# A change to a kernel

A Trainium2 kernel in Tile for eight cores. Each change is traced through the code before it is run; then its result is given, and at the end why.

## The inputs

From the reference program:

~~~python
D_MODEL = 2048
BATCH = 1
SEQ = 256
DEPTH = 1
CHUNK = 64
Q_BLOCK = 128
MEM_LEN = 256
EPS = 1e-6
CONV_WIDTH = 1024
SHORT_CONV_K = 3
DIFF_HEADS = 8
DIFF_QK_DIM = 64
DIFF_V_DIM = 2 * DIFF_QK_DIM
DIFF_QK_WIDTH = DIFF_HEADS * 2 * DIFF_QK_DIM
DIFF_WIDTH = DIFF_HEADS * DIFF_V_DIM
CROSS_HEADS = 4
CROSS_HEAD_DIM = 256
CROSS_WIDTH = CROSS_HEADS * CROSS_HEAD_DIM
N_BRANCH = 3
D_FF = 5632
FFN_CONV_K = 3
IN_SPLITS = (CONV_WIDTH, CONV_WIDTH, CONV_WIDTH, DIFF_QK_WIDTH, DIFF_QK_WIDTH, DIFF_WIDTH, CROSS_WIDTH)
IN_WIDTH = sum(IN_SPLITS)
IN_OFFSETS = tuple(int(o) for o in np.cumsum(IN_SPLITS)[:-1])
kernel_name = "hybrid_gated_conv_diffattn_memxattn_block"
_drawn_inputs = setup_float32
def setup_float32(seed: int = 0) -> dict:
    key = jax.random.key(0)
    ks = jax.random.split(key, 26)
    def nrm(k, shape, scale):
        return jax.random.normal(k, shape, jnp.float32) * scale
    def gain(k, shape):
        return 1.0 + 0.05 * jax.random.normal(k, shape, jnp.float32)
    L, D = DEPTH, D_MODEL
    return {
        "x": nrm(ks[0], (BATCH, SEQ, D), 1.0),
        "mem": nrm(ks[1], (BATCH, MEM_LEN, D), 1.0),
        "g_mix_pre": gain(ks[2], (L, D)),
        "w_in": nrm(ks[3], (L, D, IN_WIDTH), D ** -0.5),
        "w_gate": nrm(ks[4], (L, D, N_BRANCH * D), D ** -0.5),
        "b_gate": nrm(ks[5], (L, N_BRANCH * D), 0.02),
        "conv_w": nrm(ks[6], (L, SHORT_CONV_K, CONV_WIDTH), SHORT_CONV_K ** -0.5),
        "w_conv_out": nrm(ks[7], (L, CONV_WIDTH, D), CONV_WIDTH ** -0.5),
        "lambda_q1": nrm(ks[8], (L, DIFF_QK_DIM), 0.1),
        "lambda_k1": nrm(ks[9], (L, DIFF_QK_DIM), 0.1),
        "lambda_q2": nrm(ks[10], (L, DIFF_QK_DIM), 0.1),
        "lambda_k2": nrm(ks[11], (L, DIFF_QK_DIM), 0.1),
        "g_diff_sub": gain(ks[12], (L, DIFF_V_DIM)),
        "w_diff_out": nrm(ks[13], (L, DIFF_WIDTH, D), DIFF_WIDTH ** -0.5),
        "g_mem": gain(ks[14], (L, D)),
        "w_mem_kv": nrm(ks[15], (L, D, 2 * CROSS_WIDTH), D ** -0.5),
        "w_cross_out": nrm(ks[16], (L, CROSS_WIDTH, D), CROSS_WIDTH ** -0.5),
        "w_o": nrm(ks[17], (L, D, D), D ** -0.5),
        "g_mix_post": gain(ks[18], (L, D)),
        "g_ffn_pre": gain(ks[19], (L, D)),
        "w_up": nrm(ks[20], (L, D, 2 * D_FF), D ** -0.5),
        "ffn_conv_w": nrm(ks[21], (L, FFN_CONV_K, 2 * D_FF), FFN_CONV_K ** -0.5),
        "w_down": nrm(ks[22], (L, D_FF, D), D_FF ** -0.5),
        "g_ffn_post": gain(ks[23], (L, D)),
    }
def setup_float32(seed=0):
    import zlib
    import numpy as np
    out = dict(_drawn_inputs(seed))
    spreads = {}
    factors = {'b_gate': 8.0, 'lambda_k1': 8.0, 'lambda_q2': 8.0, 'g_mem': 8.0}
    for name, (base, spread) in spreads.items():
        noise = np.random.default_rng([zlib.crc32(name.encode()), seed]).standard_normal(out[name].shape)
        drawn = base * np.exp(spread * noise) if base else spread * noise
        out[name] = __import__('jax').numpy.asarray(drawn.astype(out[name].dtype))
    for name, factor in factors.items():
        out[name] = (out[name] * factor).astype(out[name].dtype)
    return out
def setup_inputs():
    return {k: jnp.asarray(v).astype(jnp.bfloat16) for k, v in setup_float32(0).items()}
~~~

## The kernel

This version passes the check below.

~~~python
from contextlib import ExitStack
from concourse import bass, mybir
from concourse.libnrt import PhysicalAddress, get_dma_mask_from_physical, logical_to_physical_core_id
from concourse.masks import make_identity
BF = mybir.dt.bfloat16
F32 = mybir.dt.float32
ACT = mybir.ActivationFunctionType
ALU = mybir.AluOpType
AX = mybir.AxisListType
GROUPS = [list(range(8))]
EPS = 1e-6
def input_shard_spec():
    ax = ("core_a", "core_b", "hbm")
    return {
        "conv_w": (None, None, ax),
        "w_conv_out": (None, None, ax),
        "w_diff_out": (None, None, ax),
        "w_cross_out": (None, None, ax),
        "w_o": (None, None, ax),
        "w_down": (None, None, ax),
        "g_ffn_post": (None, ax),
    }
def kernel(tc, ins, outs):
    nc = tc.nc
    V, S, G, T, SY = nc.vector, nc.scalar, nc.gpsimd, nc.tensor, nc.sync
    es = ExitStack()
    es.enter_context(tc.manual_schedule(engines={mybir.EngineType.PE, mybir.EngineType.DVE, mybir.EngineType.Activation, mybir.EngineType.Pool}))
    P = es.enter_context(tc.tile_pool(name="persist", bufs=1))
    PS = es.enter_context(tc.tile_pool(name="ps", bufs=8, space=bass.MemoryType.PSUM))
    def psum(dtype=F32):
        n = 512 if dtype == F32 else 1024
        return PS.tile([128, n], dtype, tag="ps", name="ps")
    def tt(out, a, b, op, eng=None):
        return (eng or V).tensor_tensor(out=out, in0=a, in1=b, op=op)
    def ts(out, a, s1, s2, op0, op1=None):
        if op1 is None:
            return V.tensor_scalar(out=out, in0=a, scalar1=s1, scalar2=None, op0=op0)
        return V.tensor_scalar(out=out, in0=a, scalar1=s1, scalar2=s2, op0=op0, op1=op1)
    def stt(out, a, s, b, op0, op1):
        return V.scalar_tensor_tensor(out=out, in0=a, scalar=s, in1=b, op0=op0, op1=op1)
    def act(out, a, f, **kw):
        return S.activation(out=out, in_=a, func=f, **kw)
    pid = SY.partition_id()
    pair_col = pid * 128 + (pid % 2) * 896
    GX = P.tile([128, 40, 256], BF, name="GX")
    Gt = GX[:, 0:24, :].rearrange("p (b r) f -> p b r f", b=3)
    Mt = GX[:, 24:40, :].rearrange("p (r h) (j f) -> p r h j f", h=2, j=2)
    G01 = GX[:, 0:32, :].rearrange("p (g h r) (c f) -> p g h r c f", g=2, h=2, c=2)
    G4 = GX[:, 32:40, :].rearrange("p a b -> p (a b)").rearrange("p (h r f) -> p h r f", h=2, r=8)
    def ga(b, r, h):
        return G4[:, h, r, :] if b == 4 else G01[:, b // 2, h, r, b % 2, :]
    Zt = P.tile([128, 8, 2, 2, 128], BF, name="Zt")
    Sx = P.tile([128, 2, 256], F32, name="Sx")
    STG = P.tile([128, 2, 8, 1], F32, name="STG")
    STB = P.tile([128, 8, 4], F32, name="STB")
    w_out = [P.tile([128, 8, 256], BF, name=f"wout{i}") for i in range(3)]
    w_o = P.tile([128, 16, 256], BF, name="wo")
    w_up = [P.tile([128, 8, 1408], BF, name="wup0"), None]
    xg2 = P.tile([128, 16, 256], BF, name="xg2")
    PT = P.tile([128, 128], F32, name="PT")
    PRa = P.tile([16, 128], BF, name="PRa")
    PRm = P.tile([32, 128], BF, name="PRm")
    PRb = P.tile([64, 128], BF, name="PRb")
    idb = P.tile([128, 128], BF, name="idb")
    idf = P.tile([128, 128], F32, name="idf")
    onesf = P.tile([128, 128], F32, name="onesf")
    onesb = P.tile([128, 128], BF, name="onesb")
    rbc = P.tile([128, 256], F32, name="rbc")
    rA = P.tile([128, 2, 128], BF, name="rA")
    r2 = P.tile([128, 2, 128], F32, name="r2")
    rT = P.tile([128, 2], F32, name="rT")
    half = P.tile([128, 8], F32, name="halfc")
    xoT = P.tile([128, 2, 256], BF, name="xoT")
    xo = P.tile([128, 2, 256], BF, name="xo")
    gpost = P.tile([128, 256], BF, name="gpost")
    gates = P.tile([128, 6, 256], BF, name="gates")
    mT = P.tile([128, 2, 2, 128], BF, name="mT")
    zb = P.tile([128, 2, 2, 128], BF, name="zb")
    lam4 = P.tile([128, 4, 64], BF, name="lam4")
    qz = P.tile([128, 2, 256], BF, name="qz")
    kT = P.tile([128, 256], BF, name="kT")
    XV = P.tile([128, 256], BF, name="XV")
    xq = P.tile([128, 256], BF, name="xq")
    kc = P.tile([128, 256], BF, name="kc")
    XM = P.tile([128, 256], BF, name="XM")
    ccn = P.tile([128, 256], BF, name="ccn")
    cvn = P.tile([128, 256], BF, name="cvn")
    ecm = tc.tile_pool(name="early", bufs=1)
    E = ecm.__enter__()
    w_pr = [E.tile([128, 16, 256], BF, name=f"wpr{i}") for i in range(3)]
    w_cb = E.tile([128, 16, 128], BF, name="wcb")
    R = [E.tile([128, 2, 256], BF, name=f"rp{i}") for i in range(4)]
    w_g = [E.tile([128, 16, 256], BF, name=f"wg{i}") for i in range(3)]
    xt = E.tile([128, 2, 2048], BF, tag="xt", name="xt")
    xg = E.tile([128, 16, 256], BF, name="xg")
    memT = E.tile([128, 16, 256], BF, name="memT")
    xv = ins["x"][0].rearrange("(t p) d -> p t d", p=128)
    inflight = []
    params = []
    win = [6.0]
    SYNC = mybir.DependencyInfo(mybir.DependencyClass.Sync, mybir.DependencyReason.DATA)
    def wload(out, in_, cost):
        ins_ = SY.dma_start(out=out, in_=in_)
        tot = cost
        for prev, c in reversed(inflight):
            if tot + c > win[0]:
                tc.add_manual_dep(ins_.ins, prev, SYNC, reason="bounded prefetch")
                break
            tot += c
        inflight.append((ins_.ins.name, cost))
        for _ in range(2):
            if params:
                params.pop(0)()
    def load_x(eng, t, lo, hi):
        eng.dma_start(out=xt[:, t, lo:hi], in_=xv[:, t, lo:hi])
    def load_row(eng, dst, n):
        eng.dma_start(out=dst, in_=ins[n][0].rearrange("(a b) -> a b", b=128))
    def load_pair(i):
        src_, off = ((ins["w_in"], 3072), (ins["w_in"], 5120), (ins["w_mem_kv"], 0), (ins["w_in"], 1024))[i]
        src = src_[0].rearrange("(k p) c -> p k c", p=128)[:, :, bass.ds(pair_col + off, 256)]
        for q in range(2):
            wload(w_pr[i][:, q * 8:q * 8 + 8], src[:, q * 8:q * 8 + 8], 1.58)
    def load_cb():
        src = ins["w_in"][0].rearrange("(k p) c -> p k c", p=128)[:, :, bass.ds(pid * 128, 128)]
        for q in range(2):
            wload(w_cb[:, q * 8:q * 8 + 8], src[:, q * 8:q * 8 + 8], 1.46)
    def load_gate(i):
        src = ins["w_gate"][0].rearrange("(k p) c -> p k c", p=128)[:, :, bass.ds(pid * 256 + i * 2048, 256)]
        for q in range(2):
            wload(w_g[i][:, q * 8:q * 8 + 8], src[:, q * 8:q * 8 + 8], 1.58)
    R_MIX, R_MEM, R_FFN, R_BG, R_CW, R_SUB, R_GO, R_FG, R_FV, R_FH, R_GF = 0, 16, 32, 64, 70, 73, 74, 76, 91, 106, 109
    load_x(SY, 0, 0, 512)
    load_x(S, 1, 0, 512)
    load_row(SY, PRa[:], "g_mix_pre")
    load_x(S, 1, 512, 1024)
    load_x(SY, 0, 512, 1024)
    load_x(S, 1, 1024, 2048)
    load_x(SY, 0, 1024, 2048)
    make_identity(nc, idb[:])
    V.memset(PRb[:], 0.0)
    V.memset(onesf[:], 1.0)
    make_identity(nc, idf[:])
    G.memset(half[:], -0.5)
    V.memset(onesb[:], 1.0)
    V.memset(qz[64:128, 0, :], 0.0)
    V.memset(qz[0:64, 1, :], 0.0)
    B0 = 64
    fcw = ins["ffn_conv_w"][0].rearrange("t (h c) -> t h c", h=2)
    def prow(r, n, src):
        SY.dma_start(out=PRb[r - B0:r - B0 + n, :], in_=src)
    def fold(src):
        return src.rearrange("(a b) -> a b", b=128)
    mem = E.tile([128, 2, 2048], BF, name="mem")
    w_pr.append(E.tile([128, 16, 256], BF, tag="xt", name="wpr3"))
    mv_ = ins["mem"][0].rearrange("(t p) d -> p t d", p=128)
    load_pair(0)
    load_row(SY, PRm[0:16], "g_mem")
    load_row(SY, PRm[16:32], "g_ffn_pre")
    win[0] = 4.2
    load_gate(0)
    for i, n in enumerate(("lambda_q1", "lambda_k1", "lambda_q2", "lambda_k2")):
        SY.dma_start(out=lam4[:, i, :], in_=ins[n][0].partition_broadcast(128))
    for t in range(2):
        wload(mem[:, t, :], mv_[:, t, :], 1.57)
    params += [lambda i=i: prow(R_BG + 2 * i, 2, fold(ins["b_gate"][0][bass.ds(pid * 256 + i * 2048, 256)])) for i in range(3)]
    params.append(lambda: prow(R_SUB, 1, ins["g_diff_sub"][:, :]))
    params.append(lambda: prow(R_CW, 3, ins["conv_w"][0]))
    params.append(lambda: prow(R_GO, 2, fold(ins["g_mix_post"][0][bass.ds(pid * 256, 256)])))
    params.append(lambda: prow(R_GF, 2, fold(ins["g_ffn_pre"][0][bass.ds(pid * 256, 256)])))
    for r, h in ((R_FG, 0), (R_FV, 1)):
        for t in range(3):
            params.append(lambda r=r, h=h, t=t: prow(r + 5 * t, 5, fold(fcw[t, h, bass.ds(pid * 704, 640)])))
    for h in range(2):
        params.append(lambda h=h: SY.dma_start(out=PRb[R_FH - B0:R_FH - B0 + 3, h * 64:h * 64 + 64], in_=fcw[:, h, bass.ds(pid * 704 + 640, 64)]))
    load_pair(1)
    load_pair(2)
    load_pair(3)
    load_cb()
    load_gate(1)
    SY.dma_start(out=xo[:], in_=xv[:, :, bass.ds(pid * 256, 256)])
    load_gate(2)
    for i, n in ((1, "w_diff_out"), (2, "w_cross_out"), (0, "w_conv_out")):
        wload(w_out[i][:], ins[n][0].rearrange("(k p) c -> p k c", p=128), 1.58)
    wov = ins["w_o"][0].rearrange("(k p) c -> p k c", p=128)
    win[0] = 3.6
    for q in range(2):
        wload(w_o[:, q * 8:q * 8 + 8], wov[:, q * 8:q * 8 + 8], 1.58)
    SY.dma_start(out=gpost[:], in_=ins["g_ffn_post"][0].partition_broadcast(128))
    upv = ins["w_up"][0].rearrange("(k p) c -> p k c", p=128)
    def load_up(kk):
        ks = slice(kk * 4, kk * 4 + 4)
        kl = slice(kk % 2 * 4, kk % 2 * 4 + 4)
        for q in range(2):
            kq, sq = slice(kl.start + 2 * q, kl.start + 2 * q + 2), slice(ks.start + 2 * q, ks.start + 2 * q + 2)
            for lo, n, off, c in ((0, 704, 0, 1.08), (768, 640, 5632, 0.98)):
                wload(w_up[kk // 2][:, kq, lo:lo + n], upv[:, sq, bass.ds(pid * 704 + off, n)], c)
        wload(w_up[kk // 2][:, kl, 704:768], upv[:, ks, bass.ds(pid * 704 + 5632 + 640, 64)], 0.37)
    win[0] = 3.6
    load_up(0)
    load_up(1)
    c1cm = tc.collective(replica_groups=GROUPS, sems=14, shared_outs=[GX[:], Zt[:], Sx[:], STG[:], STB[:], qz[:], kT[:], XV[:], xq[:], kc[:], XM[:], ccn[:], cvn[:]])
    c1 = c1cm.__enter__()
    def send(cc, sem, pieces, to=range(8)):
        n_eng = 16 // len(to)
        for arm in tc.SwitchCoreId([mybir.EngineType.Pool], n=256):
            me = arm.logical % 8
            base = arm.logical - me
            phys = [logical_to_physical_core_id(base + r, arm.node_id_4 & 1, trn_type="TRN2") for r in range(8)]
            taken, tr = 0, []
            reach = {d: get_dma_mask_from_physical(phys[me], phys[d]) for d in (me ^ t for t in to)}
            for d in sorted(reach, key=lambda d: bin(reach[d]).count("1")):
                free = reach[d] & ~taken
                mask = sum(1 << e for e in [e for e in range(16) if free >> e & 1][:n_eng])
                taken |= mask
                pa = PhysicalAddress.from_phys(phys[d])
                mine = [(src, bass.Dst(dst, rid=pa.rid, pnc=pa.pnc, write_sem=cc.sems[sem].sem)) for src, dst in pieces(me, d)]
                if len(mine) == 1:
                    tr.append(bass.RemoteDMATransfer(dma_engine_mask=mask, srcs=[mine[0][0]], dsts=[mine[0][1]], alu_op=0))
                else:
                    tr.append(bass.RemoteDMATransfer(dma_engine_mask=mask, pieces=[([bass.Src(s_)], [d_]) for s_, d_ in mine], alu_op=0))
            cc.remote_dma_fused(tr)
        return 16
    def allgather(cc, dst, src, sem, acq):
        inc = send(cc, sem, lambda me, d: [(src, dst(me))])
        cc.wait_inc(cc.sems[sem], inc, acquire=[acq])
    def col(r):
        return PT[:, r:r + 1]
    def stats(src, name):
        ss = E.tile([128, 2, 2], F32, name=f"ss{name}")
        def part(h, eng):
            for t in range(2):
                junk = E.tile([128, 1024], BF, tag=f"junk{eng}", name="junk")
                v = src[:, t, h * 1024:(h + 1) * 1024]
                if eng == 0:
                    act(junk[:], v, ACT.Square, accum_out=ss[:, t, h:h + 1])
                else:
                    V.scalar_tensor_tensor(out=junk[:], in0=v, scalar=1.0, in1=v, op0=ALU.mult, op1=ALU.mult, accum_out=ss[:, t, h:h + 1])
        def fin(rc):
            s1 = E.tile([128, 2], F32, name=f"s1{name}")
            ms = P.tile([128, 2], F32, name=f"ms{name}")
            tt(s1[:], ss[:, :, 0], ss[:, :, 1], ALU.add)
            ts(ms[:], s1[:], 1.0 / 2048, EPS, ALU.mult, ALU.add)
            tt(rc, ms[:], half[:, 0:2], ALU.pow, eng=G)
            return ms
        return part, fin
    def bcast(dst, c, n):
        dg = E.tile([128, 2, 128], F32, tag="diag", name="diag")
        for t in range(2):
            ts(dg[:, t, :], idf[:], c[:, t:t + 1], None, ALU.mult)
        p = psum()
        for t in range(2):
            T.matmul(p[:, t * 128:(t + 1) * 128], lhsT=onesf[:], rhs=dg[:, t, :], start=True, stop=True)
        act(dst, p[:, 0:256], ACT.Copy)
    def transpose_in(src, dst, grow, k4, dve):
        p = psum(BF)
        for j in range(4):
            k = k4 * 4 + j
            for t in range(2):
                T.transpose(p[:, j * 256 + t * 128:j * 256 + t * 128 + 128], src[:, t, k * 128:(k + 1) * 128], idb[:])
        for j in range(4):
            k = k4 * 4 + j
            pj = p[:, j * 256:(j + 1) * 256]
            if dve:
                ts(dst[:, k, :], pj, col(grow + k), None, ALU.mult)
            else:
                act(dst[:, k, :], pj, ACT.Copy, scale=col(grow + k))
        return p
    def proj(w, src, p, cols=slice(0, 128)):
        for k in range(16):
            T.matmul(p, lhsT=w[:, k, cols], rhs=src[:, k, :], start=(k == 0), stop=(k == 15))
    S.preload_act_table(ACT.Exp)
    warm = psum()
    for _ in range(24):
        T.matmul(warm[:, 0:128], lhsT=idb[:], rhs=idb[:], start=True, stop=True)
    ptp = psum(BF)
    T.transpose(ptp[:, 0:16], PRa[:], idb[0:16, 0:16])
    V.tensor_copy(out=PT[:, 0:16], in_=ptp[:, 0:16])
    xpart, xfin = stats(xt, "x")
    pxt = [transpose_in(xt, xg, R_MIX, k4, k4 % 2 == 0) for k4 in range(2)]
    xpart(0, 0)
    pxt += [transpose_in(xt, xg, R_MIX, k4, k4 % 2 == 0) for k4 in range(2, 4)]
    xpart(1, 1)
    msx = xfin(rT[:])
    def evac2(k4):
        for j in range(4):
            k = k4 * 4 + j
            if k4 % 2 == 0:
                ts(xg2[:, k, :], pxt[k4][:, j * 256:(j + 1) * 256], col(R_FFN + k), None, ALU.mult)
            else:
                act(xg2[:, k, :], pxt[k4][:, j * 256:(j + 1) * 256], ACT.Copy, scale=col(R_FFN + k))
    vv = E.tile([128, 2, 128], BF, name="vv")
    pd = E.tile([128, 2, 2, 256], BF, name="pd")
    G.memset(pd[:], 0.0)
    def pair_mm(i, src):
        ps2 = psum()
        for c in range(2):
            proj(w_pr[i], src, ps2[:, c * 256:(c + 1) * 256], slice(c * 128, c * 128 + 128))
        return ps2
    def pair_send(i, ps2, rb, dsts, acq):
        tt(R[i][:], ps2[:].rearrange("p (c f) -> p c f", c=2), rb[:].unsqueeze(1).broadcast_to([128, 2, 256]), ALU.mult)
        inc = send(c1, 10 + i, lambda me, d: dsts(me % 2, R[i][:, d % 2]), to=[0, 1])
        c1.wait_inc(c1.sems[10 + i], inc, acquire=acq)
    pp = pair_mm(0, xg)
    bcast(rbc[:], rT, "r")
    ptp = psum(BF)
    T.transpose(ptp[:, 0:32], PRm[:], idb[0:32, 0:32])
    pair_send(0, pp, rbc, lambda kind, r: [(r[0:64], qz[0:64, 0]), (r[64:128], qz[64:128, 1])] if kind == 0 else [(r, kT[:])], [qz[:], kT[:]])
    V.tensor_copy(out=PT[:, 16:48], in_=ptp[:, 0:32])
    for k4 in range(4):
        evac2(k4)
    hb = P.tile([128, 6], F32, name="hb")
    ggo = P.tile([128, 2], F32, name="ggo")
    go5 = P.tile([128, 2], F32, name="go5")
    def gate_mm(b, q, ps2):
        for j in range(2):
            for k in range(q * 8, q * 8 + 8):
                T.matmul(ps2[:, j * 256:(j + 1) * 256], lhsT=w_g[b][:, k, j * 128:(j + 1) * 128], rhs=xg[:, k, :],
                         start=(k == 0 and j == 0), stop=(k == 15), skip_group_check=True)
    def gate_ev(b, ps2):
        for j in range(2):
            gt = E.tile([128, 256], F32, tag="gt", bufs=2, name="gt")
            tt(gt[:], ps2[:, j * 256:(j + 1) * 256], rbc[:], ALU.mult)
            act(gates[:, b * 2 + j, :], gt[:], ACT.Tanh, scale=0.5, bias=hb[:, b * 2 + j:b * 2 + j + 1])
    pg0 = psum()
    gate_mm(0, 0, pg0)
    gate_mm(0, 1, pg0)
    mpart, mfin = stats(mem, "m")
    mpart(1, 0)
    mpart(0, 1)
    rM = E.tile([128, 2], F32, name="rM")
    rmb = E.tile([128, 256], F32, name="rmb")
    mfin(rM[:])
    pscore = []
    for t2 in range(2):
        nk = 128 * (t2 + 1)
        p = psum()
        pv = p.rearrange("p (c k) -> p c k", c=2)
        for c2_ in range(2):
            T.matmul(pv[:, c2_, 0:nk], lhsT=qz[:, c2_, t2 * 128:(t2 + 1) * 128], rhs=kT[:, 0:nk], start=True, stop=True)
        pscore.append(pv)
    lp = E.tile([128, 2, 64], F32, name="lp")
    ls = E.tile([128, 2], F32, name="ls")
    le = E.tile([128, 2], F32, name="le")
    nlam = E.tile([128, 1], F32, name="nlam")
    mx = E.tile([128, 2, 2], F32, name="mx")
    nb = E.tile([128, 2, 2], F32, name="nb")
    sm = E.tile([128, 2, 2], F32, name="sm")
    rs = E.tile([128, 2, 2], F32, name="rs")
    aa = E.tile([128, 2, 256], BF, name="aa")
    aT = E.tile([128, 2, 256], BF, name="aT")
    for t in range(2):
        nk = 128 * (t + 1)
        pv = pscore[t]
        for hh in range(2):
            n = nk - 64 + 64 * hh
            hs = slice(hh * 64, hh * 64 + 64)
            V.tensor_reduce(out=mx[hs, t, :], in_=pv[hs, :, 0:n], axis=AX.X, op=ALU.max)
        ts(nb[:, t, :], mx[:, t, :], -0.125, None, ALU.mult)
        for hh in range(2):
            n = nk - 64 + 64 * hh
            hs = slice(hh * 64, hh * 64 + 64)
            for c in range(2):
                act(pd[hs, t, c, 0:n], pv[hs, c, 0:n], ACT.Exp, scale=0.125, bias=nb[hs, t, c:c + 1], accum_out=sm[hs, t, c:c + 1])
    for k4 in (0, 1, 2, 3):
        transpose_in(mem, memT, R_MEM, k4, k4 != 3)
    dgm = E.tile([128, 2, 128], F32, tag="diag", name="dgm")
    for t in range(2):
        ts(dgm[:, t, :], idf[:], rM[:, t:t + 1], None, ALU.mult)
    pp = pair_mm(1, xg)
    pair_send(1, pp, rbc, lambda kind, r: [(r, XV[:] if kind == 0 else xq[:])], [XV[:], xq[:]])
    for i in range(2):
        tt(lp[:, i, :], lam4[:, 2 * i, :], lam4[:, 2 * i + 1, :], ALU.mult)
    V.tensor_reduce(out=ls[:], in_=lp[:], axis=AX.X, op=ALU.add)
    act(le[:], ls[:], ACT.Exp)
    tt(nlam[:], le[:, 1:2], le[:, 0:1], ALU.subtract)
    ts(nlam[:], nlam[:], -0.2, None, ALU.add)
    for t in range(2):
        nk = 128 * (t + 1)
        V.reciprocal(out=rs[:, t, :], in_=sm[:, t, :])
        tt(rs[:, t, 1:2], rs[:, t, 1:2], nlam[:], ALU.mult)
        ta = E.tile([128, 256], F32, tag="gt", bufs=2, name="ta")
        ts(ta[:, 0:nk], pd[:, t, 1, 0:nk], rs[:, t, 1:2], None, ALU.mult)
        stt(aa[:, t, 0:nk], pd[:, t, 0, 0:nk], rs[:, t, 0:1], ta[:, 0:nk], ALU.mult, ALU.add)
    vc = E.tile([128, 2, 128], BF, name="vc")
    def token_major(dst, src):
        p = psum(BF)
        for t in range(2):
            T.transpose(p[:, t * 128:(t + 1) * 128], src[:, t * 128:(t + 1) * 128], idb[:])
        act(dst.rearrange("p a b -> p (a b)"), p[:, 0:256], ACT.Copy)
    so = E.tile([128, 2], F32, name="so")
    ro = E.tile([128, 2], F32, name="ro")
    jk = E.tile([128, 128], BF, name="jk")
    on = E.tile([128, 2, 128], BF, name="on")
    pm = psum()
    proj(w_pr[2], memT, pm[:, 0:256], slice(0, 128))
    pq = psum()
    for t in range(2):
        T.matmul(pq[:, t * 128:(t + 1) * 128], lhsT=onesf[:], rhs=dgm[:, t, :], start=True, stop=True)
    act(rmb[:], pq[:, 0:256], ACT.Copy)
    proj(w_pr[2], memT, pm[:, 256:512], slice(128, 256))
    pair_send(2, pm, rmb, lambda kind, r: [(r, kc[:] if kind == 0 else XM[:])], [kc[:], XM[:]])
    p2 = psum(BF)
    T.transpose(p2[:, 0:128], aa[:, 0, 0:128], idb[:])
    for kb in range(2):
        T.transpose(p2[:, 128 + kb * 128:256 + kb * 128], aa[:, 1, kb * 128:(kb + 1) * 128], idb[:])
    V.tensor_copy(out=aT[:, 0, :], in_=p2[:, 0:256])
    V.tensor_copy(out=aT[:, 1, 128:256], in_=p2[:, 256:384])
    ptp = psum(BF)
    T.transpose(ptp[:, 0:64], PRb[:], idb[0:64, 0:64])
    V.tensor_copy(out=PT[:, 64:128], in_=ptp[:, 0:64])
    ts(hb[:], PT[:, R_BG:R_BG + 6], 0.5, None, ALU.mult)
    ts(go5[:], PT[:, R_GO:R_GO + 2], 0.5, None, ALU.mult)
    tt(ggo[:], go5[:], PT[:, R_GF:R_GF + 2], ALU.mult)
    gate_ev(0, pg0)
    token_major(vv, XV)
    pp = psum()
    proj(w_pr[3], xg, pp[:, 0:256], slice(0, 128))
    pso = psum()
    for t in range(2):
        for kb in range(t + 1):
            T.matmul(pso[:, t * 128:(t + 1) * 128], lhsT=aT[:, kb, t * 128:(t + 1) * 128], rhs=vv[:, kb, :], start=(kb == 0), stop=(kb == t))
    for t in range(2):
        act(jk[:], pso[:, t * 128:(t + 1) * 128], ACT.Square, accum_out=so[:, t:t + 1])
    ts(so[:], so[:], 1.0 / 128, EPS, ALU.mult, ALU.add)
    tt(ro[:], so[:], half[:, 0:2], ALU.pow, eng=G)
    for t in range(2):
        ts(on[:, t, :], pso[:, t * 128:(t + 1) * 128], ro[:, t:t + 1], 0.8, ALU.mult, ALU.mult)
    cbn = E.tile([128, 256], BF, name="cbn")
    pcb = psum()
    proj(w_cb, xg, pcb[:, 0:256])
    tt(cbn[:], pcb[:, 0:256], rbc[:], ALU.mult)
    So = E.tile([128, 2, 256], F32, name="So")
    p = psum()
    for t2 in range(2):
        T.matmul(p[:, t2 * 256:(t2 + 1) * 256], lhsT=xq[:, t2 * 128:(t2 + 1) * 128], rhs=kc[:], start=True, stop=True)
    act(So.rearrange("p a b -> p (a b)"), p[:], ACT.Copy)
    inc = send(c1, 0, lambda me, d: [(So[:], Sx[:])], to=[1])
    c1.wait_inc(c1.sems[0], inc, acquire=[Sx[:]])
    proj(w_pr[3], xg, pp[:, 256:512], slice(128, 256))
    pair_send(3, pp, rbc, lambda kind, r: [(r, ccn[:] if kind == 0 else cvn[:])], [ccn[:], cvn[:]])
    p = psum(BF)
    for t2 in range(2):
        T.transpose(p[:, t2 * 128:(t2 + 1) * 128], on[:, t2, :], idb[:])
    dT = E.tile([128, 256], BF, name="dT")
    ts(dT[:], p[:, 0:256], col(R_SUB), None, ALU.mult)
    allgather(c1, lambda r: Gt[:, 1, r], dT[:], 1, Gt[:, 1])
    token_major(vc, XM)
    Ss = E.tile([128, 2, 256], F32, tag="pd", name="Ss")
    cmx = E.tile([128, 2], F32, name="cmx")
    csm = E.tile([128, 2], F32, name="csm")
    pc = So
    pb = E.tile([128, 2, 256], BF, name="pb")
    pT = E.tile([128, 2, 256], BF, name="pT")
    uu = E.tile([128, 258], BF, name="uu")
    cT = E.tile([128, 256], BF, name="cT")
    oT = E.tile([128, 256], BF, name="oT")
    G.memset(uu[:, 0:2], 0.0)
    for t in range(2):
        tt(Ss[:, t, :], So[:, t, :], Sx[:, t, :], ALU.add)
    V.tensor_reduce(out=cmx[:], in_=Ss[:], axis=AX.X, op=ALU.max)
    ts(cmx[:], cmx[:], -0.0625, None, ALU.mult)
    for t in range(2):
        act(pc[:, t, :], Ss[:, t, :], ACT.Exp, scale=0.0625, bias=cmx[:, t:t + 1], accum_out=csm[:, t:t + 1])
    pg1 = psum()
    gate_mm(1, 0, pg1)
    gate_mm(1, 1, pg1)
    V.reciprocal(out=csm[:], in_=csm[:])
    for t in range(2):
        ts(pb[:, t, :], pc[:, t, :], csm[:, t:t + 1], None, ALU.mult)
    p = psum(BF)
    for kb in range(2):
        for t in range(2):
            T.transpose(p[:, kb * 256 + t * 128:kb * 256 + t * 128 + 128], pb[:, t, kb * 128:(kb + 1) * 128], idb[:])
    act(pT.rearrange("p a b -> p (a b)"), p[:, 0:512], ACT.Copy)
    px0 = psum(BF)
    for j in range(2):
        for t in range(2):
            T.transpose(px0[:, j * 256 + t * 128:j * 256 + t * 128 + 128], xo[:, t, j * 128:(j + 1) * 128], idb[:])
    p = psum()
    for kb in range(2):
        T.matmul(p[:, 0:256], lhsT=vc[:, kb, :], rhs=pT[:, kb, :], start=(kb == 0), stop=(kb == 1))
    act(oT[:], p[:, 0:256], ACT.Copy)
    allgather(c1, lambda r: Gt[:, 2, r], oT[:], 2, Gt[:, 2])
    cy = E.tile([128, 256], F32, tag="gt", bufs=2, name="cy")
    tt(uu[:, 2:258], ccn[:], cvn[:], ALU.mult)
    ts(cy[:], uu[:, 2:258], col(R_CW + 2), None, ALU.mult)
    stt(cy[:], uu[:, 1:257], col(R_CW + 1), cy[:], ALU.mult, ALU.add)
    stt(cy[:], uu[:, 0:256], col(R_CW), cy[:], ALU.mult, ALU.add)
    tt(cT[:], cy[:], cbn[:], ALU.mult)
    allgather(c1, lambda r: Gt[:, 0, r], cT[:], 3, Gt[:, 0])
    pg2 = psum()
    gate_mm(2, 0, pg2)
    gate_ev(1, pg1)
    act(xoT.rearrange("p a b -> p (a b)"), px0[:, 0:512], ACT.Copy)
    gate_mm(2, 1, pg2)
    gate_ev(2, pg2)
    S.preload_act_table(ACT.Sqrt)
    ecm.__exit__(None, None, None)
    L = es.enter_context(tc.tile_pool(name="late", bufs=1, reuse_waits="tile"))
    w_up[1] = L.tile([128, 8, 1408], BF, name="wup1")
    load_up(2)
    w_dn = L.tile([128, 5, 8, 256], BF, name="wdn")
    w_dh = L.tile([128, 4, 256], BF, name="wdh")
    GH = L.tile([128, 4, 256], BF, name="GH")
    Ft = L.tile([128, 8, 2, 258], BF, name="Ft")
    X2 = L.tile([128, 8, 2, 256], BF, name="X2")
    h2 = L.tile([128, 2, 16, 128], BF, tag="h2", name="h2")
    dnv = ins["w_down"][0].rearrange("(c r) n -> c r n", r=704)
    HS = [slice(0, 128), slice(128, 256)]
    for h in range(2):
        mp = L.tile([128, 3, 2, 128], F32, tag="mp", bufs=2, name="mp")
        for b in (1, 2):
            p = psum()
            for j in range(2):
                for k in range(8):
                    T.matmul(p[:, j * 128:(j + 1) * 128], lhsT=w_out[b][:, k, j * 128:(j + 1) * 128], rhs=Gt[:, b, k, HS[h]],
                             start=(k == 0), stop=(k == 7))
            stt(mp[:, b], gates[:, b * 2:b * 2 + 2, HS[h]], 1.0, p[:, 0:256].rearrange("p (j f) -> p j f", j=2), ALU.add, ALU.mult)
        tt(mp[:, 1], mp[:, 1], mp[:, 2], ALU.add)
        for j in range(2):
            p = psum()
            for k in range(8):
                T.matmul(p[:, 0:128], lhsT=w_out[0][:, k, j * 128:(j + 1) * 128], rhs=Gt[:, 0, k, HS[h]],
                         start=(k == 0), stop=(k == 7))
            stt(mp[:, 0, j], gates[:, j, HS[h]], 1.0, p[:, 0:128], ALU.add, ALU.mult)
            tt(mT[:, h, j], mp[:, 1, j], mp[:, 0, j], ALU.add)
        allgather(c1, lambda r: Mt[:, r, h], mT[:, h], 4 + h, Mt[:, :, h])
    def spin(n):
        w = psum()
        for _ in range(n):
            T.matmul(w[:, 0:128], lhsT=idb[:], rhs=idb[:], start=True, stop=True)
    zg = L.tile([128, 2, 2, 128], BF, name="zg")
    epsc = L.tile([128, 1], F32, name="epsc")
    G.memset(epsc[:], EPS)
    prs = []
    rc = L.tile([128, 2], F32, name="rc")
    rq = L.tile([128, 2], F32, name="rq")
    st = L.tile([128, 2, 1], F32, name="st")
    stb = L.tile([128, 4], F32, name="stb")
    def wo_mm(h, pz, j):
        for k in range(16):
            T.matmul(pz[j][:, 0:128], lhsT=w_o[:, k, j * 128:(j + 1) * 128], rhs=Mt[:, k // 2, h, k % 2, :],
                     start=(k == 0), stop=(k == 15))
    def wo_send(h, pz):
        pr = L.tile([128, 3, 2, 128], BF, tag="pr", bufs=2, name="pr")
        prs.append(pr)
        for j in range(2):
            act(pr[:, 0, j], pz[j][:, 0:128], ACT.Square, scale=0.5)
            act(zb[:, h, j, :], pz[j][:, 0:128], ACT.Copy, scale=ggo[:, j:j + 1])
    def wo_prod(h, pz):
        pr = prs[h]
        for j in range(2):
            ts(zg[:, h, j, :], pz[j][:, 0:128], go5[:, j:j + 1], None, ALU.mult)
        tt(pr[:, 1], zg[:, h], xoT[:, :, HS[h]], ALU.mult)
        return tt(pr[:, 2], zg[:, h], zg[:, h], ALU.mult)
    def wo_stat(h):
        pa = psum()
        for j in range(2):
            T.matmul(pa[:, 0:1], lhsT=prs[h][:, 0, j, :], rhs=onesb[:, 0:1], start=(j == 0), stop=(j == 1))
        V.tensor_copy(out=st[:, h, 0:1], in_=pa[:, 0:1])
        inc = send(c1, 6 + h, lambda r, d: [(zb[:, h], Zt[:, r, h]), (st[:, h, 0:1], STG[:, h, r, 0:1])])
        c1.wait_inc(c1.sems[6 + h], inc, acquire=[Zt[:, :, h], STG[:, h]])
    def wo_stat2():
        pa = psum()
        for h in range(2):
            for q in (1, 2):
                o = h * 2 + q - 1
                for j in range(2):
                    T.matmul(pa[:, o:o + 1], lhsT=prs[h][:, q, j, :], rhs=onesb[:, 0:1], start=(j == 0), stop=(j == 1))
        V.tensor_copy(out=stb[:], in_=pa[:, 0:4])
        allgather(c1, lambda r: STB[:, r], stb[:], 8, STB[:])
    def rstd(out, src, scale):
        act(out, src, ACT.Sqrt, scale=scale, bias=epsc[:, 0:1])
        V.reciprocal(out=out, in_=out)
    def combine(h):
        sg = L.tile([128, 4], F32, tag="sg", bufs=2, name="sg")
        V.tensor_reduce(out=sg[:, 0:1], in_=STG[:, h, :, 0], axis=AX.X, op=ALU.add)
        rstd(rc[:, h:h + 1], sg[:, 0:1], 1.0 / 2048)
        dgb = L.tile([128, 128], BF, tag="dgb", bufs=2, name="dgb")
        ts(dgb[:], idb[:], rc[:, h:h + 1], None, ALU.mult)
        pa = psum()
        T.matmul(pa[:, 0:128], lhsT=onesb[:], rhs=dgb[:], start=True, stop=True)
        act(rA[:, h, :], pa[:, 0:128], ACT.Copy)
    def combine2a():
        sb = L.tile([128, 2, 2], F32, name="sb")
        V.tensor_reduce(out=sb.rearrange("p h q -> p (h q)"), in_=STB[:].rearrange("p r q -> p q r"), axis=AX.X, op=ALU.add)
        tq = L.tile([128, 2], F32, name="tq")
        tt(tq[:], sb[:, :, 1], rc[:], ALU.mult)
        stt(tq[:], sb[:, :, 0], 2.0, tq[:], ALU.mult, ALU.add)
        tt(tq[:], tq[:], rc[:], ALU.mult)
        stt(tq[:], tq[:], 1.0 / 2048, msx[:], ALU.mult, ALU.add)
        tt(rq[:], tq[:], half[:, 0:2], ALU.pow, eng=G)
    def combine2b():
        dg = L.tile([128, 2, 128], F32, name="dgf")
        for h in range(2):
            ts(dg[:, h, :], idf[:], rq[:, h:h + 1], None, ALU.mult)
        p = psum()
        for h in range(2):
            T.matmul(p[:, h * 128:(h + 1) * 128], lhsT=onesf[:], rhs=dg[:, h, :], start=True, stop=True)
        act(r2.rearrange("p h f -> p (h f)"), p[:, 0:256], ACT.Copy)
    def make_h2(h, k, n):
        zr = L.tile([128, 4, 128], BF, tag="zr", bufs=2, name="zr")
        zin = Zt[:, k // 2:(k + n) // 2, h]
        tt(zr[:, 0:n].rearrange("p (r j) f -> p r j f", j=2), zin, rA[:, h, :].unsqueeze(1).unsqueeze(1).broadcast_to([128, n // 2, 2, 128]), ALU.mult)
        tt(h2[:, h, k:k + n, :], zr[:, 0:n], xg2[:, k:k + n, HS[h]], ALU.add)
    un = L.tile([128, 11, 258], BF, name="un")
    G.memset(un[:, :, 0:2], 0.0)
    def lw(k, lo):
        return w_up[k // 8][:, k % 8, lo:lo + 128]
    avs = {}
    FG, FV, FH = R_FG, R_FV, R_FH
    class Blk:
        def __init__(self, b, h, p):
            self.b, self.h, self.p = b, h, p
            self.nc_ = 2 if b < 5 else 1
            self.taps = ([[col(FG + 5 * t + b) for t in range(3)], [col(FV + 5 * t + b) for t in range(3)]]
                         if b < 5 else [[col(FH + t) for t in range(3)]])
        def s1(self):
            b, o, n = self.b, self.h * 128, self.nc_
            i = 2 * b
            if n == 2:
                tt(un[:, i:i + 2, o + 2:o + 130], self.p.rearrange("p (c f) -> p c f", c=2),
                   r2[:, self.h, :].unsqueeze(1).broadcast_to([128, 2, 128]), ALU.mult)
            else:
                tt(un[:, i, o + 2:o + 130], self.p, r2[:, self.h, :], ALU.mult)
            self.y2 = L.tile([128, 2, 128], BF, tag="y2", bufs=2, name="y2")
            self.y1 = L.tile([128, 2, 128], BF, tag="y1", bufs=2, name="y1")
            for c in range(n):
                act(self.y2[:, c], un[:, i + c, o + 2:o + 130], ACT.Copy, scale=self.taps[c][2])
                act(self.y1[:, c], un[:, i + c, o + 1:o + 129], ACT.Copy, scale=self.taps[c][1])
        def s2(self):
            o, n, i = self.h * 128, self.nc_, 2 * self.b
            self.y = L.tile([128, 2, 128], F32, tag="y", bufs=2, name="y")
            tt(self.y2[:, 0:n], self.y2[:, 0:n], self.y1[:, 0:n], ALU.add)
            for c in range(n):
                stt(self.y[:, c], un[:, i + c, o:o + 128], self.taps[c][0], self.y2[:, c], ALU.mult, ALU.add)
            self.th = L.tile([128, 128], F32, tag="th", bufs=2, name="th")
            if n == 2:
                act(self.th[:], self.y[:, 0], ACT.Tanh, scale=0.5)
            else:
                act(self.th[0:64], self.y[0:64, 0], ACT.Tanh, scale=0.5)
                act(self.y[0:64, 1], self.y[64:128, 0], ACT.Copy)
        def s3(self):
            b, h = self.b, self.h
            if b < 5:
                stt(self.th[:], self.th[:], 1.0, self.y[:, 0], ALU.add, ALU.mult)
                if b % 2 == 0:
                    avs[h, b // 2] = L.tile([128, 2, 128], BF, tag="av", bufs=2, name="av")
                av = avs[h, b // 2]
                tt(av[:, b % 2], self.th[:], self.y[:, 1], ALU.mult)
                if b % 2 == 1:
                    g_ = b // 2
                    allgather(c2, lambda r: G01[:, g_, h, r], av[:], h * 3 + g_, G01[:, g_, h])
            else:
                stt(self.th[0:64], self.th[0:64], 1.0, self.y[0:64, 0], ALU.add, ALU.mult)
                ah = L.tile([64, 128], BF, tag="ah", bufs=2, name="ah")
                tt(ah[:], self.th[0:64], self.y[0:64, 1], ALU.mult)
                inc = send(c2, h * 3 + 2, lambda r, d: [(avs[h, 2][:, 0], G4[:, h, r]),
                                                        (ah[:], GH[64 * (r % 2):64 * (r % 2) + 64, r // 2, HS[h]])])
                c2.wait_inc(c2.sems[h * 3 + 2], inc, acquire=[G4[:, h], GH[:, :, HS[h]]])
    pipe = []
    def feed(blk):
        if blk is not None:
            blk.s1()
        if len(pipe) >= 2 and pipe[-2] is not None:
            pipe[-2].s3()
        if pipe and pipe[-1] is not None:
            pipe[-1].s2()
        pipe.append(blk)
    def up_inner(h, b):
        p = psum()
        for c in range(2):
            for k in range(16):
                T.matmul(p[:, c * 128:(c + 1) * 128], lhsT=lw(k, c * 768 + b * 128), rhs=h2[:, h, k, :], start=(k == 0), stop=(k == 15))
        return p
    def up_half(h):
        p = psum()
        for k in range(16):
            T.matmul(p[:, 0:128], lhsT=lw(k, 640), rhs=h2[:, h, k, :], start=(k == 0), stop=(k == 15))
        return p
    pz0 = [psum(), psum()]
    pz1 = [psum(), psum()]
    spin(8)
    wo_mm(0, pz0, 0)
    wo_mm(0, pz0, 1)
    wo_send(0, pz0)
    wo_stat(0)
    spin(14)
    inflight.clear()
    inflight.append((wo_prod(0, pz0).ins.name, 9.0))
    load_up(3)
    win[0] = 2.6
    for b in range(5):
        wload(w_dn[:, b], dnv[:, b * 128:(b + 1) * 128, :].rearrange("c p n -> p c n"), 1.58)
    for h in range(2):
        wload(w_dh[h * 64:h * 64 + 64], dnv[h::2, 640:704, :].rearrange("c p n -> p c n"), 0.37)
    wo_mm(1, pz1, 0)
    wo_mm(1, pz1, 1)
    wo_send(1, pz1)
    wo_stat(1)
    spin(20)
    combine(0)
    for k, n in ((0, 2), (2, 2), (4, 4), (8, 4), (12, 4)):
        make_h2(0, k, n)
    wo_prod(1, pz1)
    pg = [psum() for _ in range(2)]
    def up_outer(k):
        for b in range(3):
            for c in range(2):
                o = (b % 2) * 256 + c * 128
                T.matmul(pg[b // 2][:, o:o + 128], lhsT=lw(k, c * 768 + b * 128), rhs=h2[:, 0, k, :],
                         start=(k == 0 and o == 0), stop=(k == 15), skip_group_check=True)
    for k in range(10):
        up_outer(k)
    wo_stat2()
    combine(1)
    S.preload_act_table(ACT.Exp)
    for k in range(10, 16):
        up_outer(k)
    make_h2(1, 0, 4)
    combine2a()
    x2T = L.tile([128, 2, 256], BF, name="x2T")
    x2o = L.tile([128, 2, 256], BF, name="x2o")
    for hh in range(2):
        zr2 = L.tile([128, 2, 128], F32, tag="zr2", bufs=2, name="zr2")
        tt(zr2[:], zg[:, hh], rA[:, hh, :].unsqueeze(1).broadcast_to([128, 2, 128]), ALU.mult, eng=G)
        tt(x2T[:, :, HS[hh]], zr2[:], xoT[:, :, HS[hh]], ALU.add, eng=G)
    make_h2(1, 4, 4)
    make_h2(1, 8, 4)
    p3 = up_inner(0, 3)
    combine2b()
    make_h2(1, 12, 4)
    c1cm.__exit__(None, None, None)
    c2 = es.enter_context(tc.collective(
        replica_groups=GROUPS, sems=9, shared_outs=[GX[:], GH[:], Ft[:], X2[:]]))
    p4 = up_inner(0, 4)
    feed(Blk(0, 0, pg[0][:, 0:256]))
    feed(Blk(1, 0, pg[0][:, 256:512]))
    px = psum(BF)
    for j in range(2):
        for t in range(2):
            T.transpose(px[:, t * 256 + j * 128:t * 256 + j * 128 + 128], x2T[:, j, t * 128:(t + 1) * 128], idb[:])
    act(x2o.rearrange("p a b -> p (a b)"), px[:, 0:512], ACT.Copy)
    allgather(c2, lambda r: X2[:, r], x2o[:], 6, X2[:])
    ph = up_half(0)
    feed(Blk(2, 0, pg[1][:, 0:256]))
    feed(Blk(3, 0, p3[:, 0:256]))
    feed(Blk(4, 0, p4[:, 0:256]))
    feed(Blk(5, 0, ph[:, 0:128]))
    for b in range(5):
        p = up_inner(1, b)
        feed(Blk(b, 1, p[:, 0:256]))
    ph = up_half(1)
    feed(Blk(5, 1, ph[:, 0:128]))
    feed(None)
    feed(None)
    S.preload_act_table(ACT.Sqrt)
    ot = L.tile([128, 2, 2048], BF, tag="h2", name="ot")
    ov = outs[0][0].rearrange("(t p) d -> p t d", p=128)
    pay = L.tile([128, 2, 258], BF, name="pay")
    ss = L.tile([128, 2], F32, name="ssd")
    def down(t):
        pz = psum()
        for b in range(5):
            for c in range(8):
                T.matmul(pz[:, 0:256], lhsT=ga(b, c, t), rhs=w_dn[:, b, c, :], start=(b == 0 and c == 0), stop=False)
        for c in range(4):
            T.matmul(pz[:, 0:256], lhsT=GH[:, c, HS[t]], rhs=w_dh[:, c, :], start=False, stop=(c == 3))
        jd = L.tile([128, 256], BF, tag="jd", bufs=2, name="jd")
        act(jd[:], pz[:, 0:256], ACT.Square, scale=0.5, accum_out=ss[:, t:t + 1])
        stt(pay[:, t, 0:256], pz[:, 0:256], 0.5, gpost[:], ALU.mult, ALU.mult)
        V.tensor_copy(out=pay[:, t, 256:257], in_=ss[:, t:t + 1])
        tt(pay[:, t, 257:258], ss[:, t:t + 1], pay[:, t, 256:257], ALU.subtract)
        allgather(c2, lambda r: Ft[:, r, t], pay[:, t], 7 + t, Ft[:, :, t])
    def final(t):
        st3 = L.tile([128, 3], F32, tag="st3", bufs=2, name="st3")
        V.tensor_reduce(out=st3[:, 0:1], in_=Ft[:, :, t, 256:258], axis=AX.XY, op=ALU.add)
        rstd(st3[:, 2:3], st3[:, 0:1], 1.0 / 2048)
        ov4 = ot[:, t, :].rearrange("p (r f) -> p r f", f=256)
        tm = L.tile([128, 4, 256], BF, tag="tm", bufs=2, name="tm")
        act(tm[:], Ft[:, 4:8, t, 0:256], ACT.Copy, scale=st3[:, 2:3])
        stt(ov4[:, 0:2, :], Ft[:, 0:2, t, 0:256], st3[:, 2:3], X2[:, 0:2, t, :], ALU.mult, ALU.add)
        SY.dma_start(out=ov[:, t, 0:512], in_=ot[:, t, 0:512])
        stt(ov4[:, 2:4, :], Ft[:, 2:4, t, 0:256], st3[:, 2:3], X2[:, 2:4, t, :], ALU.mult, ALU.add)
        SY.dma_start(out=ov[:, t, 512:1024], in_=ot[:, t, 512:1024])
        tt(ov4[:, 4:8, :], tm[:], X2[:, 4:8, t, :], ALU.add)
        S.dma_start(out=ov[:, t, 1024:2048], in_=ot[:, t, 1024:2048])
    down(0)
    down(1)
    final(0)
    final(1)
    es.close()
~~~

## The check

Each version is built for the chip and then run in the instruction-level simulator with its race detector on. The run must end, and the outputs must be finite and agree with the reference within bounds. A version can fail by a data race, a semaphore race, a deadlock, NaN or inf, wrong values, a read of memory that it has not written, or a refusal by the build. The simulator fills memory that was never written with NaN and refuses most reads of bytes that still belong to an earlier tile. Tile gives a tile its slot at its first write; tiles of one tag take their slots in the order in which the code first writes them, while other ready work may be reordered; a deadlock over slots is found when the kernel is built.

## Change 1, to the kernel above

~~~diff
--- before.py
+++ after.py
@@ -198,8 +198,9 @@
     win[0] = 3.6
     load_up(0)
     load_up(1)
-    c1cm = tc.collective(replica_groups=GROUPS, sems=14, shared_outs=[GX[:], Zt[:], Sx[:], STG[:], STB[:], qz[:], kT[:], XV[:], xq[:], kc[:], XM[:], ccn[:], cvn[:]])
+    c1cm = tc.collective(replica_groups=GROUPS, sems=28, shared_outs=[GX[:], Zt[:], Sx[:], STG[:], STB[:], qz[:], kT[:], XV[:], xq[:], kc[:], XM[:], ccn[:], cvn[:]])
     c1 = c1cm.__enter__()
+    sent = {}
     def send(cc, sem, pieces, to=range(8)):
         n_eng = 16 // len(to)
         for arm in tc.SwitchCoreId([mybir.EngineType.Pool], n=256):
@@ -218,8 +219,13 @@
                     tr.append(bass.RemoteDMATransfer(dma_engine_mask=mask, srcs=[mine[0][0]], dsts=[mine[0][1]], alu_op=0))
                 else:
                     tr.append(bass.RemoteDMATransfer(dma_engine_mask=mask, pieces=[([bass.Src(s_)], [d_]) for s_, d_ in mine], alu_op=0))
-            cc.remote_dma_fused(tr)
+            local = cc.sems[len(cc.sems) // 2 + sem]
+            cc.remote_dma_fused(tr, local_sem=local)
+        sent[id(cc), sem] = [src for d in range(2) for src, _ in pieces(d, d ^ to[0])]
         return 16
+    def finish(cc, sems):
+        for sem in sems:
+            cc.wait_inc(cc.sems[len(cc.sems) // 2 + sem], 16, acquire_for_writing=sent[id(cc), sem], block_collective=True)
     def allgather(cc, dst, src, sem, acq):
         inc = send(cc, sem, lambda me, d: [(src, dst(me))])
         cc.wait_inc(cc.sems[sem], inc, acquire=[acq])
@@ -448,7 +454,7 @@
     Ss = E.tile([128, 2, 256], F32, tag="pd", name="Ss")
     cmx = E.tile([128, 2], F32, name="cmx")
     csm = E.tile([128, 2], F32, name="csm")
-    pc = So
+    pc = Ss
     pb = E.tile([128, 2, 256], BF, name="pb")
     pT = E.tile([128, 2, 256], BF, name="pT")
     uu = E.tile([128, 258], BF, name="uu")
@@ -495,6 +501,7 @@
     gate_mm(2, 1, pg2)
     gate_ev(2, pg2)
     S.preload_act_table(ACT.Sqrt)
+    finish(c1, (10, 11, 12, 13, 0, 1, 2, 3))
     ecm.__exit__(None, None, None)
     L = es.enter_context(tc.tile_pool(name="late", bufs=1, reuse_waits="tile"))
     w_up[1] = L.tile([128, 8, 1408], BF, name="wup1")
@@ -645,7 +652,7 @@
             if b < 5:
                 stt(self.th[:], self.th[:], 1.0, self.y[:, 0], ALU.add, ALU.mult)
                 if b % 2 == 0:
-                    avs[h, b // 2] = L.tile([128, 2, 128], BF, tag="av", bufs=2, name="av")
+                    avs[h, b // 2] = L.tile([128, 2, 128], BF, tag="av", bufs=6, name="av")
                 av = avs[h, b // 2]
                 tt(av[:, b % 2], self.th[:], self.y[:, 1], ALU.mult)
                 if b % 2 == 1:
@@ -730,9 +737,10 @@
     p3 = up_inner(0, 3)
     combine2b()
     make_h2(1, 12, 4)
+    finish(c1, (4, 5, 6, 7, 8))
     c1cm.__exit__(None, None, None)
     c2 = es.enter_context(tc.collective(
-        replica_groups=GROUPS, sems=9, shared_outs=[GX[:], GH[:], Ft[:], X2[:]]))
+        replica_groups=GROUPS, sems=18, shared_outs=[GX[:], GH[:], Ft[:], X2[:]]))
     p4 = up_inner(0, 4)
     feed(Blk(0, 0, pg[0][:, 0:256]))
     feed(Blk(1, 0, pg[0][:, 256:512]))
@@ -789,4 +797,5 @@
     down(1)
     final(0)
     final(1)
+    finish(c2, range(9))
     es.close()
~~~

### Trace

1. The hunks, in order.
- `sems=14` becomes `sems=28` for c1; a dict `sent` is added.
- `send` passes `local_sem=local`, index `len(cc.sems) // 2 + sem`, and records its source operands. `finish` waits for 16 on those semaphores with `acquire_for_writing` and `block_collective=True`.
- `pc = So` becomes `pc = Ss`, so the exponentials land in another E tile.
- `finish(c1, (10, 11, 12, 13, 0, 1, 2, 3))` is added before E closes.
- Tag `av` goes from 2 to 6 buffers in L.
- `finish(c1, (4, 5, 6, 7, 8))` is added before c1 closes; c2 goes from 9 to 18 semaphores.
- `finish(c2, range(9))` is added before `es.close()`.

2. Do the local indices collide with the arrival ones? In c1 half is 14. Arrival indices are 10 to 13 (pair sends), 0 (scores), 1, 2, 3, then 4+h, 6+h and 8, so at most 13. Local ones are 24 to 27, 14 to 17 and 18 to 22, so at most 27 of 28. In c2 half is 9: arrivals are h*3+g (0, 1, 3, 4), h*3+2 (2, 5), 6, and 7+t (7, 8); local ones are 9 to 17 of 18. Within each collective each local semaphore belongs to one send, so no two of its sends share one. 28 and then 18 is a small share of the 256 on the core, of which some are reserved.

3. Is 16 the right local count? With `to=range(8)`, `n_eng = 16 // 8 = 2`, and 8 transfers use 16 engines. With `to=[0, 1]`, 2 transfers of 8 engines use 16. With `to=[1]`, one transfer uses 16. `taken` keeps the masks disjoint. The DMA page of the Trainium skill describes one ordered increment per participating engine, only the full 16 meaning completion, for ordinary DMAs. How `remote_dma_fused` posts `local_sem`, per engine or per piece, is not printed. The arrival side suggests per engine: in the qz send a sender of kind 0 has two pieces for each destination, yet 2 senders times 8 engines gives the 16 waited for. On that reading the local wait is met exactly by the whole send; a residual doubt stays.

4. Does `sent` name every byte that is read? `pieces(d, d ^ to[0])` runs for d = 0 and 1.
- Pair send 0: d=0 gives kind 0 with `R[0][:, 0]`, split in two partition halves; d=1 gives kind 1 with `R[0][:, 1]`. Both halves of R[0] are covered, and R[1] to R[3] likewise.
- Sem 0: `to[0]` is 1, and both trips give `So[:]`.
- Gathers: both trips give the one source; the dst lambdas index ranks 0 and 1, which exist.
- Sem 6+h: `zb[:, h]` and `st[:, h, 0:1]`. Sem h*3+2: `avs[h, 2][:, 0]` and `ah[:]`. The list is built at the call, so later rebinding of `p`, `h` or `av` does not alter it. `range(8)[0]` is legal.
The key `id(cc)` cannot be recycled, since `c1` stays bound while c2 exists.

5. Is any source rewritten while its transfer may still be reading? Before the change `act(pc[:, t, :], ...)` wrote So after its send. Now it writes Ss, and So is left alone until `finish`. R[i], dT, oT, cT, mT[:, h], zb[:, h], st[:, h], stb, x2o and pay[:, t] are each filled once before their send; second trips use other slices. For `ah`, two tiles are made in two buffers. For `av`, tiles arise at b = 0, 2, 4 for h = 0 and 1: six tiles in six slots, so none displaces an earlier one. With 2 slots the third tile would have needed the slot of an earlier one; that question is gone.

6. Is Ss safe in place? Ss has tag `pd`, 2*256*4 = 2048 bytes, the size of pd (2*2*256*2). Its first write follows the last reads of pd in the aa computation. `V.tensor_reduce(out=cmx[:], in_=Ss[:]...)` reads all of Ss; the activations need cmx as bias, so they follow it. Each activation reads and writes `Ss[:, t, :]` at the same element positions, t=0 then t=1, disjoint halves. Then `ts(pb[:, t, :], pc[:, t, :], csm...)` reads the exponentials just written, and nothing after wants raw scores. Values stay those of before.

7. Does E's memory pass to L too early? The sources in E are R[0..3] (10 to 13), So (0), dT (1), oT (2), cT (3); the first `finish` lists exactly these eight, ahead of `ecm.__exit__`. A tile's release depends on all its accessors, and `acquire_for_writing` makes the wait one of them. The L tiles on the bytes of these sources therefore follow the local completion.

8. Does L still fit? Growth is 4*512 = 2048 bytes. Padded to 32 bytes, P is 100512. E: weights, R and the four 8192-byte activations make 90112; the other tiles bring it to 111904. P+E = 212416 against about 212,800.
L large tiles: wup1 22528, wdn 20480, wdh 2048, GH 2048, Ft 8256, X2 8192, h2/ot 8192 make 71744. Then mp 6144, zg 1024, pr 3072, dgb 512, dgf 1024, zr 2048, un 5696 make 91264. Then y2 1024, y1 1024, y 2048, th 1024, av 3072, ah 512, x2T and x2o 2048, zr2 2048, pay 1056, jd 1024, tm 4096 make 110240. Small ones add 384: 110624. P+L = 211136, under the limit and below the E phase, which is unchanged.

9. Can the new waits hang? The first `finish` comes after all eight sends in code order, and each local increment follows from the core's own transfer, needing no later instruction here. The c1 sends 4 to 8 precede the second: `wo_stat2()` issues 8 before it. All nine c2 sends precede the last, since `down(1)` issues 8 and `feed(None)` twice drains the pipe, so s3 of `Blk(5, 1)` issues sem 5. If the waits stand on Pool they delay later Pool work; no peer needs that work to let these transfers finish. Which engine `block_collective` stalls is not printed.

10. Are other operands affected? No PSUM tile, matmul flag or arrival wait moves. `es.close()` closes c2 first, then L, so ah, av, pay and x2o outlive the last wait.

11. Weighing: no certain fault was found. The riskiest new access is the in-flight reading of R, So, dT, oT and cT next to L's reuse of E, closed by `finish(c1, (10, 11, 12, 13, 0, 1, 2, 3))` before `ecm.__exit__`. Ranked after it is the unprinted local count: a different number of increments would give a semaphore race or a hang. The forecast is a pass.

Verdict before the run: it passes the check (chance of passing: 77 in 100).

### Result

The version passed the check.

## Why change 1 passed

A near version failed with a data race:

~~~text
concourse.bass_interp.WorkerRaceCondition: Worker process crashed during simulation: 2 (exit code 1), 4 (exit code 1), 8 (exit code 1)
Worker 2 raised bass_rust.RaceCondition: Single-core race (core 1)
WRITE(So_1472) without proper synchronization with prior op READ(So_1472) that updates collective_14_88 to 16, but this WRITE only waited on collective_14_88 >= 0. The prior op reads the source of core 1's remote-DMA group 4: 0 of 1 directions arrived. The prior op is SDMA packets on hostgen queue block 1 (after this core's REBASE #1) engines 0,1,2,3,4,5,6,7,8,9,10,11,12,13,14,15 (#4 on engine 0).
[cut]
~~~

From that version to this one:

~~~diff
--- before.py
+++ after.py
@@ -455,5 +455,5 @@
     cmx = E.tile([128, 2], F32, name="cmx")
     csm = E.tile([128, 2], F32, name="csm")
-    pc = So
+    pc = Ss
     pb = E.tile([128, 2, 256], BF, name="pb")
     pT = E.tile([128, 2, 256], BF, name="pT")
~~~

The risk is a source buffer rewritten while its remote DMA still reads it. With `local_sem=local`, the end of that read counts on a local semaphore, and `finish` declares the count later. `acquire_for_writing=` orders only this core's writes that come after the declaration.

So was most exposed. It is sent on slot 0, and soon after the activations write `pc[:, t, :]`. `finish(c1, (10, 11, 12, 13, 0, 1, 2, 3))` stands much later, after `gate_ev(2, pg2)`.

`pc = Ss` puts the exponentials in a tile that no send reads, so So has no write left between its send and that `finish`. Ss is rewritten element for element after the maximum is taken.

The near version differs only in `pc = So`. Its message names a WRITE of So against the READ by the remote DMA on `collective_14_88`; 14 is 28 // 2 + 0, slot 0's local semaphore. The write "only waited on collective_14_88 >= 0", so it waited for no count of that send.

`pc = So` also stood in the passing kernel, where `remote_dma_fused(tr)` had no `local_sem`. The printed lines do not show what ordered that write after the read there.

On a chip. No chip run of this version is shown, and a pass in the simulator leaves that open.

The trace in hindsight. Step 5 decided it: "Now it writes Ss, and So is left alone until `finish`". It did not say that a later `finish` could not protect an earlier write, but closed the question by the right line.

The space totals recount to 212416 for P+E and 211136 for P+L, and the semaphore indices to at most 27 and 17.

Step 3 rested on a guess about how `local_sem` counts; the near version's message, "updates collective_14_88 to 16", settles the total of 16 for slot 0, and the pass fits 16 for the rest. Step 9 left open which engine `block_collective` holds: it runs as a Pool wait, and no hang appeared.

To carry over. When a change makes send completion explicit through a local semaphore, check every write to a send's source between the send and the declaration that acquires it for writing, aliases such as `pc` included; a declaration further down does not order them.
